# A change to a kernel

A Trainium2 kernel in Tile. Each change is traced through the code before it is run; then its result is given, and at the end why.

## The inputs

From the reference program:

~~~python
D_MODEL = 1024
BATCH = 1
SEQ = 1024
DEPTH = 1
HG_EXPAND = 128
HG_HEADS = D_MODEL // HG_EXPAND
HG_DK = HG_EXPAND
HG_DV = D_MODEL // HG_HEADS
HG_QK = HG_HEADS * HG_DK
HG_WIDTH = HG_HEADS * HG_DV
HG_CHUNK = 64
RET_HEADS = D_MODEL // 256
RET_DK = D_MODEL // RET_HEADS
RET_DV = 2 * RET_DK
RET_QK = RET_HEADS * RET_DK
RET_WIDTH = RET_HEADS * RET_DV
RET_CHUNK = 128
ROPE_BASE = 10000.0
D_FF = 4 * D_MODEL
DEEPNORM_ALPHA = (2 * DEPTH) ** 0.25
DEEPNORM_BETA = (8 * DEPTH) ** -0.25
LN_EPS = 1e-5
HEAD_NORM_EPS = 1e-6
ADA_SCALE = 0.1
IN_SIZES = (HG_QK, HG_QK, HG_WIDTH, HG_WIDTH,
            RET_QK, RET_QK, RET_WIDTH, RET_WIDTH,
            D_MODEL, D_MODEL)
IN_WIDTH = sum(IN_SIZES)
kernel_name = "hgrn2_retention_gated_hybrid_deepnorm_adaln"
_drawn_inputs = setup_inputs
def setup_inputs(seed: int = 0) -> dict:
    key = jax.random.key(seed)
    ks = jax.random.split(key, 20)
    f32 = jnp.float32
    def nrm(k, shape, scale):
        return jax.random.normal(k, shape, f32) * scale
    x = nrm(ks[0], (BATCH, SEQ, D_MODEL), 1.0)
    c = nrm(ks[1], (BATCH, D_MODEL), 1.0)
    positions = jnp.broadcast_to(jnp.arange(SEQ, dtype=jnp.int32), (BATCH, SEQ))
    lb_logits = nrm(ks[2], (DEPTH, HG_QK), 0.5)
    w_ada = nrm(ks[3], (DEPTH, D_MODEL, 6 * D_MODEL), ADA_SCALE * D_MODEL ** -0.5)
    b_ada = nrm(ks[4], (DEPTH, 6 * D_MODEL), 0.01)
    w_in = nrm(ks[5], (DEPTH, D_MODEL, IN_WIDTH), D_MODEL ** -0.5)
    w_pa = nrm(ks[6], (DEPTH, HG_WIDTH, D_MODEL), HG_WIDTH ** -0.5)
    w_pb = nrm(ks[7], (DEPTH, RET_WIDTH, D_MODEL), RET_WIDTH ** -0.5)
    w_o = nrm(ks[8], (DEPTH, D_MODEL, D_MODEL), DEEPNORM_BETA * D_MODEL ** -0.5)
    ln1_g = 1.0 + nrm(ks[9], (DEPTH, D_MODEL), 0.02)
    ln1_b = nrm(ks[10], (DEPTH, D_MODEL), 0.02)
    w_up = nrm(ks[11], (DEPTH, D_MODEL, D_FF), D_MODEL ** -0.5)
    b_up = nrm(ks[12], (DEPTH, D_FF), 0.02)
    w_down = nrm(ks[13], (DEPTH, D_FF, D_MODEL), DEEPNORM_BETA * D_FF ** -0.5)
    b_down = nrm(ks[14], (DEPTH, D_MODEL), 0.02)
    ln2_g = 1.0 + nrm(ks[15], (DEPTH, D_MODEL), 0.02)
    ln2_b = nrm(ks[16], (DEPTH, D_MODEL), 0.02)
    return {"x": x, "c": c, "positions": positions, "lb_logits": lb_logits,
            "w_ada": w_ada, "b_ada": b_ada, "w_in": w_in, "w_pa": w_pa, "w_pb": w_pb,
            "w_o": w_o, "ln1_g": ln1_g, "ln1_b": ln1_b, "w_up": w_up, "b_up": b_up,
            "w_down": w_down, "b_down": b_down, "ln2_g": ln2_g, "ln2_b": ln2_b}
def setup_inputs(seed=0):
    import zlib
    import numpy as np
    out = dict(_drawn_inputs(seed))
    spreads = {}
    factors = {'b_ada': 4.632,
     'ln1_g': 2.721,
     'ln1_b': 2.771,
     'b_up': 4.681,
     'b_down': 18.06,
     'ln2_g': 8.215,
     'ln2_b': 8.181}
    for name, (base, spread) in spreads.items():
        noise = np.random.default_rng([zlib.crc32(name.encode()), seed]).standard_normal(out[name].shape)
        drawn = base * np.exp(spread * noise) if base else spread * noise
        out[name] = __import__('jax').numpy.asarray(drawn.astype(out[name].dtype))
    for name, factor in factors.items():
        out[name] = (out[name] * factor).astype(out[name].dtype)
    return out
~~~

## The kernel

This version passes the check below. Parts that the changes do not touch are left out, as marked.

~~~python
import math
from contextlib import ExitStack
from itertools import chain
import numpy as np
import concourse.bass as bass
import concourse.tile as tile
from concourse import mybir
F32 = mybir.dt.float32
F32R = mybir.dt.float32r
I32 = mybir.dt.int32
U8 = mybir.dt.uint8
AF = mybir.ActivationFunctionType
# ... lines 13 to 15 left out
P = 128
# ... lines 17 to 65 left out
        half, quad = j // s % 4, j // (4 * s) == r // (2 * s)
# ... lines 67 to 70 left out
def weave(a, b, na, nb):
    da = db = False
    ia = ib = 0
    while not (da and db):
        if not da and (db or ia * nb <= ib * na):
            ia += 1
            da = next(a, a) is a
        elif not db:
            ib += 1
            db = next(b, b) is b
def drain(g):
    for _ in g:
        pass
# ... lines 84 to 87 left out
    def tile(self, shape, dtype=F32, **kw):
        n, size = math.prod(shape[1:]), 1 if dtype == U8 else 4
        full = -(-n * size // LINE) * LINE // size
        if full == n:
            return self.pool.tile(list(shape), dtype, **kw)
        t = self.pool.tile([shape[0], full], dtype, **kw)[:, :n]
        return t if len(shape) == 2 else t.rearrange("p (a b) -> p a b", a=shape[1])
class Trunk:
    def __init__(self, ctx, tc, ins, out):
        self.ctx, self.tc, self.nc, self.i, self.out = ctx, tc, tc.nc, ins, out
# ... lines 98 to 102 left out
    def tick(self, flush=False):
        for p in self.pend:
            p[0] -= 1
        while True:
            due = next((p for p in self.pend if flush or p[0] <= 0), None)
            if due is None:
                return
            self.pend.remove(due)
            due[1]()
    def uid(self, s):
        self.n += 1
        return f"{s}_{self.n}"
    def pool(self, name, side=None, stack=None, **kw):
        p = (stack or self.ctx).enter_context(self.tc.tile_pool(name=name, bufs=1, side=side, **kw))
        return p if kw else Pool(p)
    def ps(self, tag, shape=(P, 512)):
        bufs = {"d": 3, "a": 2, "b": 1, "c": 2}[tag]
        t = self.psum.tile([P, 512], F32, tag="ps_" + tag, bufs=bufs, name=self.uid("ps" + tag))
        return t[:shape[0], :shape[1]]
    def ut(self, dt=F32R, k=4):
        t = self.up.tile([P, 2048], dt, tag="U", bufs=N_LARGE, name=self.uid("U"))
        return t.rearrange("p (k t) -> p k t", k=k)
# ... lines 125 to 133 stand in the diff
        mm(out, wh, ul, start=False, stop=False, skip_group_check=more)
        return r, mm(out, wl, uh, start=False, stop=stop, skip_group_check=more)
    def pieces(self, w, r0, c0):
        return [w[r0 + 512 * i:r0 + 512 * i + 512, c0:c0 + 256].rearrange("(k p) c -> p k c", p=P) for i in (0, 1)]
    def spec_T(self, w, r0, c0, key, place=("w", "w")):
        tiles = []
        for t in (0, 1):
            ops = []
            for i in (0, 1):
                src = (lambda a, t=t: a[:, :, t * P:(t + 1) * P])
                ops.append(((lambda d, i=i: d.rearrange("p (k c) -> p k c", k=8)[:, 4 * i:4 * i + 4, :]), i, src))
            tiles.append((key + (t,), place[t], ops))
        return self.pieces(w, r0, c0), tiles
    def spec_N(self, w, r0, c0, key):
        tiles = [(key + (i,), "w", [((lambda d: d.rearrange("p (k c) -> p k c", k=4)), i, (lambda a: a))]) for i in (0, 1)]
        return self.pieces(w, r0, c0), tiles
# ... lines 150 to 155 left out
    def specs_S(self, groups):
        V = self.nc.vector
        out, blocks = [], []
        for w, c0, key, inter in groups:
# ... lines 160 to 166 left out
            blocks.append({
# ... lines 168 to 171 left out
                "S2": lambda r, blk=blk, both=both, st=st: both("S2", st["S1"], blk(r[0], 0), ALU.subtract),
                "S3": lambda r, blk=blk, both=both: both("S3", blk(r[0], 0), blk(r[0], 1), ALU.subtract),
                "S4": lambda r, blk=blk, both=both, st=st: both("S4", blk(r[1], 0), st["S2"], ALU.subtract)})
        for g, (w, c0, key, inter) in enumerate(groups):
# ... lines 176 to 183 left out
            out.append(("next", (nk + ("A12",), "s", blocks[g + 1]["A12"])))
            out.append(("here", tail[0]))
        return out
    def specs_N7(self, w, c0, key):
        V = self.nc.vector
        out, kept = [], {}
        pc = lambda i, q, c: w[512 * i + 256 * q:512 * i + 256 * q + 256, c0 + 512 * c:c0 + 512 * c + 512].rearrange("(k p) c -> p k c", p=P)
        def pair(a, b, op, to=None):
# ... lines 192 to 194 left out
        def s1(kk):
            def f(r):
                kept[kk] = pair(r[0][:, kk % 2], r[1][:, kk % 2], ALU.add)
                return kept[kk]
            return f
        makes = (("A12", ((1, 0),), lambda kk: lambda r: r[0][:, kk % 2]),
                 ("A11", ((0, 0),), lambda kk: lambda r: r[0][:, kk % 2]),
                 ("S1", ((0, 1), (1, 1)), s1),
                 ("S2", ((0, 0),), lambda kk: lambda r: pair(kept[kk], r[0][:, kk % 2], ALU.subtract, kept[kk])),
                 ("S4", ((1, 0),), lambda kk: lambda r: pair(r[0][:, kk % 2], kept[kk], ALU.subtract)),
                 ("S3", ((0, 0), (0, 1)), lambda kk: lambda r: pair(r[0][:, kk % 2], r[1][:, kk % 2], ALU.subtract)),
# ... lines 206 to 211 left out
    def build_stream(self, phases, early):
# ... lines 213 to 215 left out
        for phase, specs in enumerate(phases):
            base = 0
            for pcs, tiles in specs:
                if pcs in ("next", "here"):
                    b = base + (2 if pcs == "next" else 0)
# ... lines 221 to 247 left out
    def _split_to(self, n):
        while self.w_split < min(n, len(self.w_tiles)):
# ... lines 250 to 258 left out
            if place == "s":
                hi = self.sp.tile([P, 512], F32R, tag="bh", bufs=6, name=self.uid("bh"))
                lo = self.sp.tile([P, 512], F32R, tag="bl", bufs=6, name=self.uid("bl"))
                src = ops(raws)
                if len(src.shape) == 3:
                    hi, lo = (a.rearrange("p (k c) -> p k c", k=4) for a in (hi, lo))
                self.split(hi, lo, src)
                self.w_done[self.w_split] = (hi, lo)
                self.w_split += 1
                continue
            if place == "U":
                t = self.ut(k=2)
                hi, lo = t[:, 0], t[:, 1]
            else:
                hi = self.wp.tile([P, 1024], F32R, tag="wh", bufs=3, name=self.uid("wh"))
                lo = self.wp.tile([P, 1024], F32R, tag="wl", bufs=3, name=self.uid("wl"))
            for d, i, s in ops:
                self.split(d(hi), d(lo), s(raws[i]))
            self.w_done[self.w_split] = (hi, lo)
            self.w_split += 1
    def W(self, key, k=8, ahead=2):
# ... lines 280 to 286 left out
        hi, lo = r
        v = (lambda x: x.rearrange("p (k c) -> p k c", k=k))
        return v(hi), v(lo)
    def dense_T(self, wh, wl, half, rhs=None, tag="d"):
# ... lines 291 to 296 left out
    def pieces_T(self, wh, wl, half):
        pd = self.ps("d")
        for k in range(KT):
            uh, ul = self.ublk(k, half)
            self.mm3(pd, wh[:, k], wl[:, k], uh, ul, k == 0, k == KT - 1)
            if k in (1, 3, 5):
                yield
        return pd
    def combine(self, name, f):
        hi, lo = self.ut(), self.ut()
        self.cb[name] = (hi, lo)
        for j in (0, 2):
            self.split(hi[:, j:j + 2], lo[:, j:j + 2], f[:, j:j + 2])
            yield
    def combos(self, Bf, tiles):
        V = self.nc.vector
        def sub(out, a, b):
            for j in (0, 2):
                V.tensor_tensor(out[:, j:j + 2], a[:, j:j + 2], b[:, j:j + 2], op=ALU.subtract)
        t1 = Bf["B11"]
        sub(t1, Bf["B12"], t1)
        yield
        yield from self.combine("T1", t1)
        yield "T1"
# ... lines 321 to 324 left out
        yield
        yield from self.combine("T2", t2)
        yield from self.combine("T3", t3)
        t4 = tiles()
        for j in range(4):
            V.tensor_tensor(t4[j], Bf["B21"][:, j], t2[:, j], op=ALU.subtract)
        self.cb["T4"] = hi, lo = self.ut(), self.ut()
        for j in range(4):
            self.split(hi[:, j], lo[:, j], t4[j])
            if j % 2:
                yield
    def product(self, pd, key, name, cb, first):
        wh, wl = self.W(key + (name,), ahead=4)
        uh, ul = self.cb[cb]
        for k in range(4):
            self.mm3(pd, wh[:, k], wl[:, k], uh[:, k], ul[:, k], first and k == 0, k == 3, more=not first)
    def et(self):
        return self.ev.tile([P, 512], F32, tag="e", bufs=self.e_bufs, name=self.uid("e"))
    def keep(self, src):
        t = self.et()
        self.nc.scalar.activation(t, src, AF.Copy)
        return t
    def seven(self, groups):
        V = self.nc.vector
        Z = self.ps("c")
        self.product(Z, groups[0][0], "A12", "B21", True)
# ... lines 351 to 357 stand in the diff
            x1 = self.keep(X)
            put(0, 0, Z, x1)
            Y = self.ps("a")
            self.product(Y, key, "S1", "T1", True)
            x3 = self.keep(Y)
            yield
            self.product(X, key, "S2", "T2", False)
            x2 = self.keep(X)
            self.product(Y, key, "S4", "B22", False)
            put(0, 1, Y, x2)
            yield
            last = g + 1 == len(groups)
            if last:
                Z = self.ps("c")
                self.product(Z, key, "A22", "T4", True)
                z = self.keep(Z)
# ... lines 374 to 382 left out
            yield
    def natural(self, key, put):
        V = self.nc.vector
        Y, X = [self.ps(c) for c in "aacc"], [self.ps(c) for c in "dddb"]
        z, x2, p5 = [], [], []
        def add(bank, kept, t, c):
            V.tensor_tensor(kept, bank, kept, op=ALU.add)
            put(t, c, kept)
        for name, cb, banks, first in (("A12", "B21", Y, True), ("A11", "B11", X, True), ("S1", "T1", Y, True),
# ... lines 392 to 394 left out
            for kk in range(4):
# ... lines 396 to 399 left out
                yield
            for t in range(4):
                if name == "A12":
                    z.append(self.keep(Y[t]))
                elif name == "A11":
                    add(X[t], z[t], t, 0)
                elif name == "S1":
                    p5.append(self.keep(Y[t]))
                elif name == "S2":
                    x2.append(self.keep(X[t]))
                elif name == "S4":
                    add(Y[t], x2[t], 4 + t, 0)
                elif name == "S3":
# ... lines 413 to 419 left out
    def consts(self):
# ... lines 421 to 432 left out
        self.ident = self.cst[:, K_ID:K_ID + P]
# ... lines 434 to 440 left out
        nc.tensor.transpose(pc, crow, self.ident[:8, :8])
# ... lines 442 to 449 left out
    def columns(self):
        nc, cp = self.nc, self.cp
        pc = self.ps("c", (P, P))
        nc.tensor.transpose(pc, self.rows, self.ident)
        nc.vector.tensor_copy(self.cols, pc)
    def forget_bound(self):
# ... lines 456 to 459 left out
        nc.vector.tensor_tensor(e, l, l, op=ALU.subtract)
# ... lines 461 to 464 left out
        nc.vector.tensor_tensor(self.lb, e, e, op=ALU.subtract)
# ... lines 466 to 479 left out
    def start(self):
# ... lines 481 to 492 left out
        for gi, (k0, nk) in enumerate(groups):
# ... lines 494 to 508 left out
            elif gi == 2:
# ... lines 510 to 530 left out
        def turn(k, hf):
            gi, kk = where[k]
            xg = loads[gi][0]
            pt = self.ps("c")
            for t in range(4):
                nc.tensor.transpose(pt[:, t * P:(t + 1) * P], xg[4 * hf + t][:, kk * P:(kk + 1) * P], self.ident)
            u = Bf[blocks[2 * (k // 4) + hf]][:, k % 4]
            nc.scalar.activation(u, pt, AF.Identity,
# ... lines 539 to 541 left out
            self.split(uh, ul, u)
# ... lines 543 to 550 left out
        for k in range(KT):
# ... lines 552 to 563 left out
            if k >= 4 and k < 7:
                next(combos)
# ... lines 566 to 572 left out
    def start_end(self, banks, combos):
# ... lines 574 to 584 left out
        drain(combos)
    def use_gate(self, dst, silu):
        def use(m, half, src, bank):
# ... lines 588 to 594 left out
    def use_turned(self, dst):
        kept = {}
        def use(m, half, src, bank):
            if m == 0:
                kept[half] = src
# ... lines 600 to 602 left out
            pe, po = kept[half], src
# ... lines 604 to 608 left out
            V.tensor_tensor(t[0], t[0], t[2], op=ALU.subtract)
# ... lines 610 to 614 left out
    def reload(self):
        t = self.ut(F32)
        self.nc.sync.dma_start(t.rearrange("p k t -> p (k t)"), self.b12_d)
        yield from self.combine("B12", t)
    def h_dense(self, h):
# ... lines 620 to 623 left out
        yield from self.h_cols(p, "hq", hd)
        yield from self.h_cols(p, "hf", hd)
    def h_cols(self, p, what, hd):
# ... lines 627 to 632 left out
        elif what == "hf":
            s["f"] = self.hp.tile([P, T], F32, tag="f", bufs=2, name=self.uid("f"))
            s["k"] = self.hp.tile([P, T], F32, tag="k", bufs=2, name=self.uid("k"))
        for hf in (0, 1):
            sl = slice(hf * 512, hf * 512 + 512)
            pd = yield from self.pieces_T(wh, wl, hf)
            if what == "hf":
# ... lines 640 to 643 left out
                nc.scalar.activation(s["k"][:, sl], s["k"][:, sl], AF.Copy, scale=self.omlb[:, h:h + 1])
# ... lines 645 to 649 left out
            yield
# ... lines 651 to 655 left out
    def h_rec(self, p, hd):
# ... lines 657 to 661 left out
        V = nc.vector
        fv = f.rearrange("p (b two) -> p two b", two=2)
        V.tensor_tensor(q[:, 2], q[:, 1], fv[:, 1], op=ALU.mult)
        yield
# ... lines 666 to 670 left out
        for bk in range(4):
            pa = ps[bk].rearrange("p (c w b) -> p c w b", c=2, w=3)
            for c in (0, 1):
                n = 2 * bk + c
                r = nc.tensor.matmul(pa[:, c], k[:, n * P:(n + 1) * P], q[:, :, n * 64:(n + 1) * 64], start=True, stop=True)
                if n == 0:
                    self.tc.keep_in_program_order(r)
# ... lines 678 to 692 left out
        for ln, sz in enumerate(H_SIZES):
# ... lines 694 to 704 left out
            yield
            ps = banks()
            for bk in range(4):
                for c in (0, 1):
# ... lines 709 to 712 left out
                    if n == 0:
                        self.tc.keep_in_program_order(r)
# ... lines 715 to 726 left out
            yield
# ... lines 728 to 735 left out
        yield
        kt, g = [], []
        for hf, tag in ((0, "b"), (1, "a")):
            pb = self.ps(tag)
            for c in range(4):
                cs = slice(hf * 512 + c * P, hf * 512 + c * P + P)
                r = nc.tensor.transpose(pb[:, c * P:(c + 1) * P], k[:, cs], self.ident)
                if c == 0:
                    self.tc.keep_in_program_order(r)
            kt.append(self.hp.tile([P, 512], F32, tag="kt", bufs=2, name=self.uid("kt")))
            nc.scalar.activation(kt[hf], pb, AF.Copy)
            g.append(self.hp.tile([P, 512], F32, tag="g", bufs=3, name=self.uid("g")))
            nc.sync.dma_start(g[hf], self.hg_d[h][:, hf * 512:hf * 512 + 512])
        yield
        vn = lambda n: v[:, n, hd * P:(hd + 1) * P]
        states = [None]
        for hf, tag in ((0, "a"), (1, "c")):
            pu = self.ps(tag)
            for c in range(4 - hf):
                r = nc.tensor.matmul(pu[:, c * P:(c + 1) * P], kt[hf][:, c * P:(c + 1) * P], vn(4 * hf + c), start=True, stop=True)
                if c == 0:
                    self.tc.keep_in_program_order(r)
# ... lines 758 to 766 left out
            yield
        for hf, tag in ((0, "c"), (1, "a")):
            po = self.ps(tag)
            prev = None
            for c in range(4):
# ... lines 772 to 775 left out
                else:
                    self.tc.keep_in_program_order(r)
# ... lines 778 to 781 left out
            nc.scalar.activation(ob, po.rearrange("p (c e) -> p c e", c=4), AF.Copy)
            sq = self.hp.tile([P, 512], F32, tag="ot", bufs=2, name=self.uid("sq")).rearrange("p (c e) -> p c e", c=4)
# ... lines 784 to 787 left out
            self.later(2, lambda ob=ob, rs=rs: [nc.scalar.activation(ob[:, c], ob[:, c], AF.Copy, scale=rs[:, c:c + 1]) for c in range(4)])
            self.later(H_DEFER, lambda ob=ob, hf=hf: self.h_out(h, hf, ob, g[hf]))
            yield
# ... lines 791 to 795 left out
    def h_out(self, h, hf, ob, g):
        nc = self.nc
        pb = self.ps("b")
        for c in range(4):
            r = nc.tensor.transpose(pb[:, c * P:(c + 1) * P], ob[:, c, :], self.ident)
            if c == 0:
                self.tc.keep_in_program_order(r)
        ot = self.hp.tile([P, 512], F32, tag="ot", bufs=2, name=self.uid("ot"))
        nc.vector.tensor_tensor(ot, pb, g, op=ALU.mult)
        nc.gpsimd.dma_start(self.oh_d[h][:, hf * 512:hf * 512 + 512], ot)
    def h_head_rec(self, h):
        for _ in self.h_rec(h // 2, h % 2):
            self.tick()
            yield
        while h == HH - 1 and self.pend:
            self.tick()
            yield
    def gate_proj(self, what, dst, ms):
        nc = self.nc
        for m in ms:
            wh, wl = self.W((what, m // 2, m % 2))
            for hf in (0, 1):
                pd = yield from self.pieces_T(wh, wl, hf)
                sg = self.wp.tile([P, 512], F32, tag="gate", bufs=2, name=self.uid("gate"))
                nc.scalar.activation(sg, pd, AF.Sigmoid)
                nc.gpsimd.dma_start(dst[m][:, hf * 512:hf * 512 + 512], sg)
                yield
    def h_merge(self):
        nc = self.nc
        o = []
        for e in range(KT):
# ... lines 827 to 834 stand in the diff
            for hf in (0, 1):
                sl = slice(hf * 512, hf * 512 + 512)
                sg = self.wp.tile([P, 512], F32, tag="gate", bufs=2, name=self.uid("sga"))
                nc.sync.dma_start(sg, self.ga_d[m][:, sl])
                pd = self.dense_T(wh, wl, hf, rhs)
                nc.vector.tensor_tensor(sg, pd, sg, op=ALU.mult)
                nc.gpsimd.dma_start(self.y1_d[m][:, sl], sg)
                yield
    def rotary(self):
        nc = self.nc
        V = nc.vector
        MAG = 12582912.0
        TWO_PI = 2.0 * math.pi
        def parts(v, bits):
            out = []
            for b in bits:
                if b is None:
# ... lines 852 to 868 left out
        pin = self.tc.keep_in_program_order
        for s in range(T // W):
# ... lines 871 to 874 left out
            pin(V.tensor_copy(a, pi))
# ... lines 876 to 880 left out
            yield
            for c in q16[:2]:
                pin(V.tensor_scalar(y, m, sgn * c, None, op0=ALU.mult))
                reduce(y, n)
                V.tensor_tensor(a, a, y, op=ALU.add)
                yield
            pin(V.scalar_tensor_tensor(a, m, sgn * q16[2], a, op0=ALU.mult, op1=ALU.add))
# ... lines 888 to 893 left out
            yield
    def rt(self, tag, shape, bufs, dt=F32):
        pool = self.ra if tag in ("ot", "rg", "stat") else self.rp
        return pool.tile(list(shape), dt, tag="r_" + tag, bufs=bufs, name=self.uid(tag))
# ... lines 898 to 901 left out
    def r_qk(self, h):
# ... lines 903 to 907 left out
        for hf in (0, 1):
            for n in (2 * hf, 2 * hf + 1):
                pb = self.ps("a")
                for c in (0, 1):
                    for e in (0, 1):
                        cc = 2 * n + c
                        nc.tensor.transpose(pb[:, c * 256 + e * P:c * 256 + (e + 1) * P], k[:, e, cc * P:(cc + 1) * P], self.ident)
                self.split(nh[:, n], nl[:, n], pb)
                st["kn"].append(tuple(a[:, n].rearrange("p (c d) -> p c d", c=2) for a in (nh, nl)))
            self.r_scores(h, hf, q, k)
            yield
    def r_scores(self, h, hf, q, k):
# ... lines 920 to 929 left out
        sf = self.rt("t", (P, 4, P), 2)
        nc.vector.tensor_tensor(sf, pa.rearrange("p (c i) -> p c i", c=4),
                                self.cst[:, K_CAUSAL:K_CAUSAL + P].unsqueeze(1).to_broadcast([P, 4, P]), op=ALU.mult)
        sh, sl = self.rt("sh", (P, 4, P), 2, F32R), self.rt("sl", (P, 4, P), 2, F32R)
        self.split(sh, sl, sf)
        self.rst[h]["s"].append((sh, sl))
    def behind(self, a, b):
        self.tc.add_manual_dep(a.ins, b.ins.name, mybir.DependencyInfo(mybir.DependencyClass.NoSync, mybir.DependencyReason.DATA),
                               reason="accumulation groups of one bank in turn")
    def r_v(self, h, n):
        nc = self.nc
        v = self.rt("v", (P, 512), 3)
        nc.sync.dma_start(v, self.rv_d[n * P:(n + 1) * P, 512 * h:512 * h + 512])
        hi, lo = self.rt("vh", (P, 512), 2, F32R), self.rt("vl", (P, 512), 2, F32R)
        sc = self.cst[:, K_VSC + h * 8 + n:K_VSC + h * 8 + n + 1]
        nc.scalar.activation(hi, v, AF.Copy, scale=sc)
        nc.vector.scalar_tensor_tensor(lo, v, sc, hi.bitcast(F32), op0=ALU.mult, op1=ALU.subtract)
        return hi, lo
    def r_head(self, h):
        nc, V = self.nc, self.nc.vector
# ... lines 950 to 954 left out
        yield from self.r_qk(h)
# ... lines 956 to 958 left out
        for n in range(8):
# ... lines 960 to 965 left out
            if n < 7:
# ... lines 967 to 969 left out
                for e in (0, 1):
# ... lines 971 to 973 left out
                    ns.append(self.rt("g", (P, 512), 4))
                    nc.scalar.activation(ns[e], G[e], AF.Copy)
# ... lines 976 to 982 left out
            nc.scalar.activation(of, po, AF.Copy, scale=self.cst[:, K_OSC + h * 8 + n:K_OSC + h * 8 + n + 1])
            self.r_norm(h, n, of)
            self.tick()
            yield
    def r_norm(self, h, n, of):
        nc, V = self.nc, self.nc.vector
        stat = self.rt("stat", (P, 16), 4)
        b6, mv, rs = stat[:, 0:6], stat[:, 8:10], stat[:, 12:13]
        V.bn_stats(b6, of)
        V.bn_aggr(mv, b6)
        V.tensor_scalar(rs, mv[:, 1:2], HEAD_EPS, None, op0=ALU.add)
        nc.gpsimd.tensor_tensor(rs, rs, self.mhalf[:, :1], op=ALU.pow)
        self.later(2, lambda: V.tensor_scalar(of, of, mv[:, 0:1], rs, op0=ALU.subtract, op1=ALU.mult))
        rg = self.rt("rg", (P, 4, P), 2)
        nc.sync.dma_start(rg, self.rg_d[h].rearrange("(e p) t -> p e t", p=P)[:, :, n * P:(n + 1) * P])
        self.later(4, lambda: self.r_out(h, n, of, rg))
    def r_out(self, h, n, of, rg):
        nc = self.nc
# ... lines 1001 to 1007 stand in the diff
        ap = self.aw
        parts = [(s, g, q) for s, g in ADA_ORDER for q in range(4)]
        loaded = {}
        def load(n):
            s, g, q = parts[n]
            c0 = s * D + 256 * g
            t = loaded[n] = ap.tile([P, 2, 256], F32, tag="adw", bufs=2, name=self.uid("adw"))
            self.nc.sync.dma_start(t, self.i["w_ada"][256 * q:256 * q + 256, c0:c0 + 256].rearrange("(k p) c -> p k c", p=P))
        load(0)
        load(1)
        yield
        ends = None
        for n, (s, g, q) in enumerate(parts):
            if q == 0:
                acc = ap.tile([P, 256], F32, tag="adacc", bufs=2, name=self.uid("acc"))
            w = loaded.pop(n)
            for j in (0, 1):
                r = self.ada_step(acc, w[:, j], 2 * q + j, q + j == 0)
                if j == 0:
                    self.tc.keep_in_program_order(r)
# ... lines 1028 to 1033 left out
            yield
# ... lines 1035 to 1058 left out
        self.nc.vector.tensor_tensor(ya, src, gb, op=ALU.mult)
        self.nc.gpsimd.tensor_tensor(ya, ya, y1, op=ALU.add)
    def merge_seven(self):
        nc, V = self.nc, self.nc.vector
        ADD, SUB = ALU.add, ALU.subtract
# ... lines 1064 to 1076 left out
        def prepare(n):
            s, jj, p = seq[n]
            left, right = stages[s][p][:2]
            if p == 0:
                raws[jj] = self.W(("pb", s, jj), ahead=2)
            r = raws[jj]
            tmp = lambda: self.mp.tile([P, 2, 512], F32, tag="s1", bufs=2, name=self.uid("s1"))
            if left == "S1":
                src = s1[jj] = tmp()
                V.tensor_tensor(src, r[0], r[1], op=ADD)
            elif left == "S2":
                if jj % 2 == 0:
                    S2.append(self.ut(F32))
                src = s2(jj)
                V.tensor_tensor(src, s1[jj], r[2], op=SUB)
            elif left == "S4":
                src = s2(jj)
                V.tensor_tensor(src, r[0], src, op=SUB)
            elif left == "S3":
                src = tmp()
                V.tensor_tensor(src, r[1], r[2], op=SUB)
            else:
                src = r[0]
            wh, wl = (self.wp.tile([P, 2, 512], F32R, tag=t, bufs=3, name=self.uid(t)) for t in ("wh", "wl"))
            self.split(wh, wl, src)
            u = self.mp.tile([P, 4, 512], F32R, tag="mv", bufs=3, name=self.uid("mv"))
            src = B({"T1": "B11", "T2": "B11", "T3": "B12", "T4": "B21"}.get(right, right), jj)
            self.split(u[:, 0:2], u[:, 2:4], src)
            if right == "B11":
                V.tensor_tensor(src, B("B12", jj), src, op=SUB)
            elif right == "B21":
                V.tensor_tensor(B("B12", jj), B("B22", jj), B("B12", jj), op=SUB)
            elif right == "T1":
                V.tensor_tensor(src, B("B22", jj), src, op=SUB)
            elif right == "T2" and jj < 2:
                V.tensor_tensor(B("B21", jj), B("B21", jj), src, op=SUB)
            elif right == "T3" and jj < 2:
                V.tensor_tensor(B("B21", jj + 2), B("B21", jj + 2), B("B11", jj + 2), op=SUB)
            parts[n] = wh, wl, u
        def multiply(n):
            s, jj, p = seq[n]
            bank, first = stages[s][p][2:]
            if bank not in banks:
                banks[bank] = [self.ps(c) for c in {"X": "dddb", "Y": "aacc"}[bank]]
            elif first and jj == 0:
                banks[bank] = [self.ps(c) for c in "aacc"]
            wh, wl, u = parts.pop(n)
            for j in (0, 1):
                for c in range(4):
                    cs = slice(c * P, c * P + P)
                    self.mm3(banks[bank][c], wh[:, j, cs], wl[:, j, cs], u[:, j], u[:, 2 + j],
                             first and jj == 0 and j == 0, jj == 3 and j == 1, more=not first)
        def copy(q, half, bank):
            for c in range(4):
                nc.scalar.activation(self.y[q, half][:, c], banks[bank][c], AF.Copy)
        def add(q, half, bank):
            for c in range(4):
                ya = self.y[q, half][:, c]
                V.tensor_tensor(ya, ya, banks[bank][c], op=ADD)
        gates = []
        prepare(0)
        prepare(1)
        for n, (s, jj, p) in enumerate(seq):
            if n + 2 < len(seq):
                prepare(n + 2)
            multiply(n)
            if s == 0:
                self.tick()
                self.tick()
            if n == 1:
                self.tick(True)
# ... lines 1148 to 1156 left out
            bank = stages[s][p][2]
            if (s, p) == (0, 0):
                copy(0, 1, bank)
            elif (s, p) == (1, 0):
                copy(0, 0, bank)
# ... lines 1162 to 1165 left out
            elif (s, p) == (2, 0):
                copy(1, 0, bank)
            elif (s, p) == (2, 1):
                copy(0, 0, bank)
            elif (s, p) == (3, 0):
                add(0, 0, bank)
                gates += [(0, 0, c) for c in range(4)]
            elif (s, p) == (3, 1):
                add(1, 0, bank)
# ... lines 1175 to 1181 left out
        nc, V = self.nc, self.nc.vector
# ... lines 1183 to 1187 left out
    def out_proj(self, first):
        nc, V, i = self.nc, self.nc.vector, self.i
# ... lines 1190 to 1216 left out
        def y_parts(t):
            yh = self.wp.tile([P, 8, P], F32R, tag="wh", bufs=3, name=self.uid("yh"))
            yl = self.wp.tile([P, 8, P], F32R, tag="wl", bufs=3, name=self.uid("yl"))
            for q in (0, 1):
                ks = slice(4 * q, 4 * q + 4)
                self.split(yh[:, ks], yl[:, ks], self.y[q, t // 4][:, :, t % 4 * P:t % 4 * P + P])
# ... lines 1223 to 1226 left out
        for t in range(8):
# ... lines 1228 to 1234 left out
                cs = slice(ch * 512, ch * 512 + 512)
                po = self.ps("d" if t else "c")
                for k in range(KT):
                    self.mm3(po, yh[:, k], yl[:, k], self.wo[k][0][:, 0, cs], self.wo[k][1][:, 0, cs], k == 0, k == KT - 1)
                V.tensor_tensor(z[:, cs], po, g1[:, cs], op=ALU.mult)
                V.scalar_tensor_tensor(z[:, cs], xt[:, cs], ALPHA, z[:, cs], op0=ALU.mult, op1=ALU.add)
                V.bn_stats(stat[:, 6 * ch:6 * ch + 6], z[:, cs])
            mv, rs = self.norm_stats(stat)
            nm = stat[:, 24:25]
            V.scalar_tensor_tensor(nm, mv[:, 0:1], -1.0, rs, op0=ALU.mult, op1=ALU.mult)
            nc.scalar.activation(z, z, AF.Identity, scale=rs, bias=nm)
            if t < 6:
                x_rows(t + 2)
            self.tick()
            if t == 0:
                cf = coefs()
# ... lines 1251 to 1258 stand in the diff
        ts = slice(tl * P, (tl + 1) * P)
        if tl == 0:
            for q in (0, 1):
                self.u2f[f"B{q + 1}{hf + 1}"] = self.ut(F32)
# ... lines 1263 to 1269 stand in the diff
                                     scale=A[:, kk:kk + 1], bias=B[:, kk:kk + 1])
        zp = self.op.tile([P, D], F32, tag="zp", bufs=1, name=self.uid("zp"))
        V.tensor_tensor(zp, z, RA, op=ALU.mult)
        V.tensor_tensor(zp, zp, RB, op=ALU.add)
# ... lines 1274 to 1280 stand in the diff
            b = f"B{q + 1}{hf + 1}"
            yield from self.combine(b, self.u2f[b])
    def keep_h(self, j, name, t):
        self.nc.gpsimd.dma_start(self.h_d[j][name], t)
    def use_square(self, j, tile, last):
        V = self.nc.vector
        h = {}
        def use(m, half, src, bank):
            nc = self.nc
            i = 2 * j + m
            t = tile() if bank else src
            nc.scalar.activation(t, src, AF.Relu, bias=self.cols[:, B_UP + i:B_UP + i + 1])
            nc.scalar.activation(t, t, AF.Square)
            h[(half, m)] = t
            name = f"L{half + 1}{m + 1}"
            if name != "L21":
                self.keep_h(j, name, t)
            if name == "L21":
                h["S3"] = tile()
                V.tensor_tensor(h["S3"], h[(0, 0)], t, op=ALU.subtract)
                self.keep_h(j, "S3", h["S3"])
            elif name == "L22":
                s1, s2 = h[(1, 0)], tile()
                V.tensor_tensor(s1, s1, t, op=ALU.add)
                self.keep_h(j, "S1", s1)
                V.tensor_tensor(s2, s1, h[(0, 0)], op=ALU.subtract)
                self.keep_h(j, "S2", s2)
                h["S2"] = s2
            if (m, half) == last:
                s4 = tile()
                V.tensor_tensor(s4, h[(0, 1)], h["S2"], op=ALU.subtract)
                self.keep_h(j, "S4", s4)
# ... lines 1313 to 1325 stand in the diff
        banks = {"Y": [self.ps(c) for c in "aacc"], "X": [self.ps(c) for c in "dddb"]}
        J = FT // 2
        stages = ((("L12", "R21", "Y", True), ("L11", "R11", "X", True)),
                  (("S1", "T1", "Y", True), ("S2", "T2", "X", False)),
                  (("S4", "R22", "Y", False), ("S3", "T3", "X", False)),
                  (("L22", "T4", "X", False),))
        seq = [(s, j, p) for s, st in enumerate(stages) for j in range(J) for p in range(len(st))]
        t2 = [self.ut(F32) for _ in range(J // 4)]
        T2 = [t2[j // 4][:, j % 4] for j in range(J)]
        loaded, parts, raws = {}, {}, {}
        def load(n):
            s, j, p = seq[n]
            t = loaded[n] = self.hp.tile([P, 512], F32, tag="hr", bufs=4, name=self.uid("hr"))
            nc.sync.dma_start(t, self.h_d[j][stages[s][p][0]])
        def prepare(n):
            s, j, p = seq[n]
            left, right = stages[s][p][:2]
            if n + 3 < len(seq) and n + 3 not in loaded:
                load(n + 3)
            if p == 0 and s < 3:
                raws[j] = self.W(("dn", s, j))
            r = raws.get(j)
            tmp = lambda: self.hp.tile([P, 512], F32, tag="tf", bufs=2, name=self.uid("tf"))
            if right == "R21":
                src = r[0][:, 1]
            elif right == "R11":
                src = r[0][:, 0]
            elif right == "T1":
                src = self.t1 = tmp()
                V.tensor_tensor(src, r[0][:, 512:], r[0][:, :512], op=ALU.subtract)
            elif right == "T2":
                src = T2[j]
                V.tensor_tensor(src, r[1], self.t1, op=ALU.subtract)
            elif right == "R22":
                src = r[0][:, 1]
            elif right == "T3":
                src = tmp()
                V.tensor_tensor(src, r[0][:, 1], r[0][:, 0], op=ALU.subtract)
                V.tensor_tensor(T2[j], r[1], T2[j], op=ALU.subtract)
            else:
                src = T2[j]
            u = self.ut()
            self.split(u[:, 0], u[:, 1], loaded.pop(n))
            self.split(u[:, 2], u[:, 3], src)
            parts[n] = u
        def multiply(n, tts, last):
            s, j, p = seq[n]
            bank, first = stages[s][p][2:]
            u = parts[n]
            for tt in tts:
                ts = slice(tt * P, tt * P + P)
                self.mm3(banks[bank][tt], u[:, 0, ts], u[:, 1, ts], u[:, 2], u[:, 3], first and j == 0, j == J - 1,
# ... lines 1378 to 1380 left out
        lo, up = slice(0, 512), slice(512, 1024)
        consts = {}
        def first_part(t, cs, bank=None):
            z = rows[t][:, cs]
            V.tensor_tensor(z, z if bank is None else bank, consts["g2"][:, cs], op=ALU.mult)
            zp = fp.tile([P, 512], F32, tag="zp", bufs=3, name=self.uid("zp"))
            nc.sync.dma_start(zp, self.z2_d[t][:, cs])
            V.tensor_tensor(z, z, zp, op=ALU.add)
            V.bn_stats(stats[:, t, 6 * (cs.start // 512):6 * (cs.start // 512) + 6], z)
        def second_part(t):
            mv, rs = self.norm_stats(stats[:, t])
            for cs in (lo, up):
                z = rows[t][:, cs]
                V.scalar_tensor_tensor(z, z, mv[:, 0:1], consts["lg"][:, cs], op0=ALU.subtract, op1=ALU.mult)
                V.scalar_tensor_tensor(z, z, rs, consts["lb"][:, cs], op0=ALU.mult, op1=ALU.add)
                nc.sync.dma_start(self.out[t * P:(t + 1) * P, cs], z)
        def keep(bank, t, cs):
            nc.scalar.activation(rows[t][:, cs], bank, AF.Copy)
        def add(bank, t, cs):
            V.tensor_tensor(rows[t][:, cs], rows[t][:, cs], bank, op=ALU.add)
# ... lines 1401 to 1408 stand in the diff
                prepare(n + AHEAD)
            if n == 4:
                for name, ap in (("g2", self.g_d[S_GATE2]), ("lg", i["ln2_g"]), ("lb", i["ln2_b"])):
                    consts[name] = self.row(fp, ap, name)
            if later:
                later.pop(0)()
            if s == 3 and j >= J - DOWN_TAIL:
                if j == J - 1:
                    for tt in range(4):
                        for m in range(n - DOWN_TAIL + 1, n + 1):
                            multiply(m, (tt,), True)
                        first_part(4 + tt, lo, banks["X"][tt])
                        second_part(4 + tt)
                continue
            multiply(n, range(4), j == J - 1)
            if j < J - 1:
                continue
            for tt in range(4):
                X, Y = banks["X"][tt], banks["Y"][tt]
                if (s, p) == (0, 0):
                    keep(Y, tt, lo)
                elif (s, p) == (0, 1):
                    add(X, tt, lo)
                    later.append(lambda tt=tt: first_part(tt, lo))
                elif (s, p) == (1, 0):
                    keep(Y, 4 + tt, up)
                elif (s, p) == (1, 1):
                    keep(X, tt, up)
                elif (s, p) == (2, 0):
                    add(Y, tt, up)
                    later.append(lambda tt=tt: first_part(tt, up))
                elif (s, p) == (2, 1):
# ... lines 1441 to 1444 left out
def build(ctx, tc, ins, out):
    k = Trunk(ctx, tc, ins, out)
# ... lines 1447 to 1464 left out
    w_in = ins["w_in"]
    kept = []
    for p in range(4):
        kept.append((("hg", p), C_HG + 256 * p, k.use_gate(lambda m, p=p: k.hg_d[2 * p + m], True)))
# ... lines 1469 to 1475 left out
    kept += light[8:]
    del light[8:]
    for h in range(RH):
        kept.append((("rq", h), C_RQ + 256 * h, k.use_turned(k.rq_d[h])))
        kept.append(light.pop(0))
        kept.append((("rk", h), C_RK + 256 * h, k.use_turned(k.rk_d[h])))
        kept.append(light.pop(0))
    first = [k.spec_T(w_in, 0, C_GB + 256 * m, ("gb", m)) for m in (0, 1)]
    plain = []
    for p in range(4):
        q = k.spec_T(w_in, 0, C_HQ + 256 * p, ("hq", p), ("w" if p else "U", "w"))
        f = k.spec_T(w_in, 0, C_HF + 256 * p, ("hf", p))
        plain.append(k.in_turn(q, f))
    for m in (2, 3):
        plain.append(k.spec_T(w_in, 0, C_GB + 256 * m, ("gb", m)))
    for n in range(10 * RH):
        if n in PA_STEPS[::2]:
            m = PA_STEPS.index(n) // 2
            pcs, tiles = k.spec_T(ins["w_pa"], 0, 256 * (m // 2), ("pa", m // 2))
            plain.append((pcs, tiles[:1]) if m % 2 == 0 else ("again", tiles[1]))
    lo, up = slice(0, 512), slice(512, 1024)
    pb = lambda i, jj, cs: ins["w_pb"][1024 * i + 256 * jj:1024 * i + 256 * jj + 256, cs].rearrange("(k p) c -> p k c", p=P)
    wo = lambda kk: k.spec_1(ins["w_o"][kk * P:(kk + 1) * P, :], ("wo", kk), "U")
    for st, blocks in enumerate((((0, lo),), ((1, lo),), ((0, up), (1, up), (0, lo)), ((1, lo), (0, lo), (0, up)), ((1, up),))):
        for jj in range(4):
            plain.append(([pb(i, jj, cs) for i, cs in blocks], [(("pb", st, jj), "raw", None)]))
            if st == 4:
                plain += [wo(kk) for kk in ((0,), (1,), (2, 3), (4, 5, 6, 7))[jj]]
    plain.append(k.spec_T(ins["w_up"], 0, 0, ("up", 0)))
    ups = [(("up", j), k.use_square(j, k.et, (1, 0))) for j in range(1, 16)]
    rest = k.specs_S([(ins["w_up"], 256 * key[1], key, False) for key, _ in ups])
    wd = ins["w_down"]
    two = lambda j, cs: wd[256 * j:256 * j + 256, cs].rearrange("(k p) c -> p k c", p=P)
    for st in range(3):
        for j in range(FT // 2):
            pcs = {0: [two(j, lo)],
                   1: [wd[256 * j:256 * j + P, :], wd[256 * j + P:256 * j + 256, up]],
                   2: [two(j, up), wd[256 * j + P:256 * j + 256, lo]]}[st]
            rest.append((pcs, [(("dn", st, j), "raw", None)]))
    wide = [(("hi",), C_HI, k.put_rows(k.hi_d, 0)), (("rv", 0), C_RV, k.put_rows(k.rv_d, 0)),
# ... lines 1516 to 1519 left out
    sevens += k.specs_S([(w_in, c0, key, key[0] in ("rq", "rk")) for key, c0, _ in kept])
    k.build_stream([first, sevens, plain, rest], {("hq", 0, 0): 1})
    with ExitStack() as sb:
# ... lines 1523 to 1532 left out
        with ExitStack() as se:
# ... lines 1534 to 1538 left out
            with ExitStack() as st:
                k.rt_p = k.pool("rotparts", "left", st)
                rotary = k.rotary()
                for n, _ in enumerate(chain(*(k.natural(key, put) for key, _, put in wide))):
                    if n >= 20 and n % 4 == 1:
                        next(rotary)
                drain(rotary)
            k.aw = k.pool("ada", "left", se)
            ada = k.ada_rest()
            for n, _ in enumerate(k.seven([(key, use) for key, _, use in kept])):
                if n // 3 < len(kept) and kept[n // 3][0][0] not in ("rq", "rk"):
                    next(ada, None)
                    if n % 3 == 2:
                        next(ada, None)
            drain(ada)
# ... lines 1554 to 1557 left out
    with ExitStack() as s:
        k.hp = k.pool("h", "right", s)
        drain(k.reload())
# ... lines 1561 to 1569 left out
        fill = chain(*(k.h_dense(h) for h in range(HH)), gb)
        for _ in range(16 + H_LEAD):
            next(fill)
        for h in range(HH):
            rec = k.h_head_rec(h)
            for n in H_FILL:
                next(rec)
                for _ in range(n):
                    next(fill)
            for _ in rec:
                next(fill)
    k.rst = {}
    k.o, k.wo, k.u2f = {}, [], {}
    with ExitStack() as sr:
        k.ra = k.pool("ra", "right", sr)
        with ExitStack() as s:
            k.rp = k.pool("r", "right", s)
# ... lines 1587 to 1594 stand in the diff
                if n == 10 * RH - 2:
                    drain(merge)
                    for half in (1, 0):
                        k.o_load(0, half)
                        k.o_load(1, half)
            drain(heads)
        for h, half in ((2, 1), (2, 0), (3, 0)):
            k.o_load(h, half)
        k.yp = k.pool("y", "right", sr)
        with ExitStack() as s:
            k.mp = k.pool("m", "right", s)
            first = k.merge_seven()
# ... lines 1607 to 1612 stand in the diff
        k.s_bufs = 4
# ... lines 1614 to 1620 stand in the diff
        sw.close()
        k.hp = k.pool("hparts", "left")
        with ExitStack() as se:
            k.ev = k.pool("ev2", "left", se)
            k.e_bufs = 14
            up = k.seven(ups)
            next(up)
            drain(combos)
            drain(up)
    k.fp = k.pool("ffn", "left")
    k.down_seven()
_INS = ["x", "c", "positions", "lb_logits", "w_ada", "b_ada", "w_in", "w_pa", "w_pb", "w_o", "ln1_g", "ln1_b",
        "w_up", "b_up", "w_down", "b_down", "ln2_g", "ln2_b"]
def kernel(**inputs):
    import concourse.bacc as bacc
    from concourse.bass_utils import run_bass_kernel_spmd
    nc = bacc.Bacc("TRN2", target_bir_lowering=False, num_devices=1)
# ... lines 1638 to 1656 left out
~~~

## The check

Each version is built for the chip and then run in the instruction-level simulator with its race detector on. The run must end, and the outputs must be finite and agree with the reference within bounds. A version can fail by a data race, a semaphore race, a deadlock, NaN or inf, wrong values, a read of memory that it has not written, or a refusal by the build. The simulator fills memory that was never written with NaN and refuses most reads of bytes that still belong to an earlier tile. Tile gives a tile its slot at its first write; tiles of one tag take their slots in the order in which the code first writes them, while other ready work may be reordered; a deadlock over slots is found when the kernel is built.

## Change 1, to the kernel above

~~~diff
--- before.py
+++ after.py
@@ -125,9 +125,9 @@
     def ublk(self, k, half):
         hi, lo = self.cb[("B11", "B12", "B21", "B22")[2 * (k // 4) + half]]
         return hi[:, k % 4], lo[:, k % 4]
-    def split(self, hi, lo, src):
-        self.nc.scalar.activation(hi, src, AF.Copy)
-        self.nc.vector.tensor_tensor(lo, src, hi.bitcast(F32), op=ALU.subtract)
+    def split(self, hi, lo, src, pin=lambda r: r):
+        pin(self.nc.scalar.activation(hi, src, AF.Copy))
+        pin(self.nc.vector.tensor_tensor(lo, src, hi.bitcast(F32), op=ALU.subtract))
     def mm3(self, out, wh, wl, uh, ul, start, stop, more=False):
         mm = self.nc.tensor.matmul
         r = mm(out, wh, uh, start=start, stop=False, skip_group_check=more)
@@ -351,7 +351,7 @@
         for g, (key, use) in enumerate(groups):
             def put(m, half, bank, kept):
                 t = self.et()
-                V.tensor_tensor(t, bank, kept, op=ALU.add)
+                self.last_sum = V.tensor_tensor(t, bank, kept, op=ALU.add)
                 use(m, half, t, False)
             X = self.ps("d")
             self.product(X, key, "A11", "B11", True)
@@ -827,8 +827,9 @@
             t = self.wr.tile([P, 1024], F32, tag="raw", bufs=4, name=self.uid("ohr"))
             nc.sync.dma_start(t, self.oh_d[e])
             o.append(self.ut(k=2))
-            self.split(o[e][:, 0], o[e][:, 1], t)
-        yield
+            self.split(o[e][:, 0], o[e][:, 1], t, self.tc.keep_in_program_order)
+            if e % 2:
+                yield
         rhs = lambda k, half: (o[k][:, 0, half * 512:half * 512 + 512], o[k][:, 1, half * 512:half * 512 + 512])
         for m in range(KT):
             wh, wl = self.W(("pa", m // 2, m % 2))
@@ -1001,7 +1002,7 @@
         pb = self.ps("a")
         for e in range(4):
             nc.tensor.transpose(pb[:, e * P:(e + 1) * P], of[:, e * P:(e + 1) * P], self.ident)
-        ot = self.rt("ot", (P, 4, P), 2)
+        ot = self.rt("ot", (P, 4, P), 3)
         nc.vector.tensor_tensor(ot, pb.rearrange("p (e t) -> p e t", e=4), rg, op=ALU.mult)
         nc.gpsimd.dma_start(self.or_d[h].rearrange("(e p) t -> p e t", p=P)[:, :, n * P:(n + 1) * P], ot)
     def ada_rest(self):
@@ -1251,8 +1252,6 @@
             self.later(1, lambda t=t, z=z: self.out_second(t, z, *cf))
             if t == 6:
                 self._split_to(self.w_next + 1)
-        self.tick(True)
-        drain(self.u2)
     def out_second(self, t, z, A, B, RA, RB):
         nc, V = self.nc, self.nc.vector
         hf, tl = t // 4, t % 4
@@ -1263,7 +1262,9 @@
         for q in (0, 1):
             pt = self.ps("a")
             for k in range(4):
-                nc.tensor.transpose(pt[:, k * P:(k + 1) * P], z[:, (4 * q + k) * P:(4 * q + k + 1) * P], self.ident)
+                r = nc.tensor.transpose(pt[:, k * P:(k + 1) * P], z[:, (4 * q + k) * P:(4 * q + k + 1) * P], self.ident)
+                if t == 7 and k == 0:
+                    self.tc.keep_in_program_order(r)
             for k in range(4):
                 kk = 4 * q + k
                 nc.scalar.activation(self.u2f[f"B{q + 1}{hf + 1}"][:, k, ts], pt[:, k * P:(k + 1) * P], AF.Identity,
@@ -1274,7 +1275,7 @@
         nc.gpsimd.dma_start(self.z2_d[t], zp)
         if t == 3:
             self.u2 = self.second_parts(0)
-        elif t > 3:
+        if 3 <= t < 7:
             next(self.u2, None)
     def second_parts(self, hf):
         for q in (0, 1):
@@ -1313,13 +1314,15 @@
         return use
     def up_plain(self):
         wt = [self.W(("up", 0, t)) for t in (0, 1)]
-        places = iter("rrrgggr")
-        tile = lambda: (self.tp.tile([P, 512], F32, tag="relu", bufs=3, name=self.uid("relu")) if next(places) == "r" else
+        places = iter("grrrgrg")
+        tile = lambda: (self.tp.tile([P, 512], F32, tag="relu", bufs=4, name=self.uid("relu")) if next(places) == "r" else
                         self.wp.tile([P, 512], F32, tag="gate", bufs=2, name=self.uid("relu")))
         use = self.use_square(0, tile, (1, 1))
         for half in (0, 1):
             for m in (0, 1):
                 use(m, half, self.dense_T(*wt[m], half), True)
+                if (half, m) == (0, 0):
+                    yield
     def down_seven(self):
         nc, V, i = self.nc, self.nc.vector, self.i
         fp = self.fp
@@ -1401,8 +1404,11 @@
         AHEAD = 5
         for n in range(3):
             load(n)
-        for n in range(AHEAD):
+        for n in range(3):
             prepare(n)
+        with self.tc.issue_after(self.last_sum.ins):
+            for n in range(3, AHEAD):
+                prepare(n)
         later = []
         for n, (s, j, p) in enumerate(seq):
             if n + AHEAD < len(seq):
@@ -1587,8 +1593,9 @@
             k.r_of = k.ut(F32)
             merge, heads = k.h_merge(), chain(*(k.r_head(h) for h in range(RH)))
             weave(fill, (next(heads) for _ in (0, 1)), 6, 1)
-            next(merge)
             for n in range(2, 10 * RH):
+                if n < 6:
+                    next(merge)
                 next(heads)
                 if n in PA_STEPS:
                     next(merge)
@@ -1607,6 +1614,10 @@
         with ExitStack() as s:
             k.op = k.pool("op", "right", s)
             k.out_proj(first)
+            plain = k.up_plain()
+            next(plain)
+            k.tick(True)
+            drain(k.u2)
     with ExitStack() as sh:
         k.w_phase = 3
         k.sp = k.pool("s2", "right", sh)
@@ -1614,7 +1625,7 @@
         with ExitStack() as s:
             k.tp = k.pool("tf", "right", s)
             drain(k.second_parts(1))
-            k.up_plain()
+            drain(plain)
             combos = k.combos(k.u2f, lambda: [k.hp.tile([P, 512], F32, tag="hr", bufs=4, name=f"t4{j}") for j in range(4)])
             while next(combos) != "T1":
                 pass
~~~

### Trace

1. The diff in order.
 - `split` gains `pin`, identity by default; it wraps the ScalarE copy and the VectorE subtract.
 - `seven.put` stores its add as `self.last_sum`.
 - `h_merge` pins its eight splits and yields after e = 1, 3, 5, 7 instead of once. Tags "raw" (4) and "U".
 - `r_out`: tag r_ot grows from 2 to 3 slots in pool `ra`.
 - `out_proj` loses `self.tick(True)` and `drain(self.u2)`.
 - `out_second` pins two transposes at t = 7, and `next(self.u2)` moves to t = 3..6.
 - `up_plain` becomes a generator with places "grrrgrg" and relu bufs 4.
 - `down_seven` puts `prepare(3)` and `prepare(4)` under `issue_after(self.last_sum.ins)`.
 - The driver takes `next(merge)` at n = 2..5, and runs `next(plain)`, `k.tick(True)`, `drain(k.u2)` inside the op scope, then `drain(plain)` later.

2. `split`. Other callers pass three arguments, and `lambda r: r` leaves them unchanged. In `h_merge` the fourth is the bound `self.tc.keep_in_program_order`, which already takes instruction handles from matmuls and from `V.tensor_copy` in `rotary`. Operands are unchanged. The subtract reads `hi`, written by another engine; pinning adds order and removes no dependency.

3. `h_merge` trip counts. Before: one `next` ran e = 0..7. Now n = 2 gives e = 0,1; n = 3 gives 2,3; n = 4 gives 4,5; n = 5 gives 6,7. Do the matmuls ever see a short `o`? `rhs` reads `o[k]` for k = 0..7, but the `for m` loop is reached only after the fourth yield, so `o` has eight entries in any case. If PA_STEPS (left out) held a value under 6, the generator would merely advance sooner. At n = 10*RH-2 = 38, `drain(merge)` finishes it.

4. Can the pinned splits lock? Each waits for a raw slot, the DMA from `oh_d[e]`, and a U slot. Raw has 4 slots: a later e reuses an earlier e's, freed by that earlier e's two split ops, which are earlier in program order. The U slots come from the hgrn phase and the `gb` fill. `weave(fill, ...)` runs until both iterators end, so those users are earlier code. The o tiles are now interleaved with head steps 2..5. Some allocations in `r_qk` and `r_head` are left out; the printed parts use `rt`, from other pools. A waiting pinned split therefore waits on earlier work only. `oh_d` is written by `h_out`, flushed by `while h == HH - 1 and self.pend`, before this phase.

5. r_ot: one more 4*128*4 = 2048 B slot. It only relaxes the DMA-release wait. The pool total cannot be formed from the printed lines.

6. `second_parts(0)` holds two `combine` calls of two yields each: four steps. Nexts now come at t = 3, 4, 5, 6. At t = 3 the generator is created and stepped in one call, after both q loops wrote columns 384..511 of B11 and B21, so the source is complete. Steps: B11 j=0, B11 j=2, B21 j=0, B21 j=2. `out_second(t)` runs at the tick of loop t+1, so `out_second(6)` runs in loop 7. All four splits precede the end of `out_proj`.

7. Does the early half-0 projection read missing data? `ublk(k, 0)` gives B11 for k < 4 and B21 for k >= 4, both complete by step 6. It does not touch B12 or B22. `out_second(7)` still pends there, but it writes only `u2f["B12"]`, `u2f["B22"]`. It is flushed by `k.tick(True)` before the op pool closes, so `z` and `zp` are still live. `second_parts(1)` comes after that. `self.cb` therefore has every half before `drain(plain)` runs half 1.

8. U slots in `out_proj`. B21's hi/lo are first written in `out_second(5)`, loop 6, one loop earlier than before, while `wo` is still needed by loop 7. If no slot is free, this split waits for loop 7's matmuls. Do those need anything behind it? They need `y_parts(7)` in the "wh"/"wl" tags and a "d" bank, not U. The splits in `combine` are unpinned, so ready work can pass them, and no printed U tile of loop 7 sits behind B21's hi/lo. There is no cycle. B12f/B22f now come after B11's hi/lo; both live on, so the live set is the same.

9. Pinned transposes at t = 7 come after the half-0 matmuls in program order. Those need `("up",0,0..1)` weights, B11/B21 and a "d" bank; none depends on `out_second(7)`. The transposes take "a" banks. In this one psum pool, different tags never share a bank.

10. `W(("up", 0, t))` now runs before `k.w_phase = 3` and before pool "s2". With `ahead=2`, might it split an "s" tile into the closed pool? `build_stream` records phases, and "up 0" is the last entry of `plain`; `rest` is the next phase. The test of `w_phase` is in lines left out, so this cannot be settled. The weights asked for belong to the current phase, and the existing `_split_to(self.w_next + 1)` already splits ("up",0,0) there. Tags wh/wl have 3 slots: yh(7), up00, up01 fit.

11. `up_plain` tiles by hand. The calls: L11 g, L12 r, L21 r, S3 r, L22 g, S2 r, S4 g. Seven letters for seven calls, so `next(places)` never runs out. The first is "g", so `self.tp`, not yet opened, is not touched; the next call is after `k.tp` is set. Relu: L12, L21 (becoming S1), S3, S2 are four tiles in 4 slots. Gate: S4 is third and needs L11's slot or L22's. L11's last readers are S3, S2's subtract and the L11 DMA, all before S4's write. S4 = L12 - S2 reads two relu tiles, both live. L11 survives the op scope because `wp` closes only at `sw.close()`, after `drain(plain)`.

12. Space for relu: tp is 8 KiB beside s2 of 16 * 2 KiB = 32 KiB, after sr, with `yp` and `ra`, has closed. The same side held 32 KiB of `m` plus `ra` and `yp` before, so this fits.

13. `last_sum`. The last `put` of `seven(ups)` runs before `down_seven`. Edges go from later VectorE instructions of prepare(3), prepare(4) to an earlier VectorE one, so no backward cycle. "dn" tiles are "raw", so `W` adds DMA loads; data waits are still generated. prepare(0..2) keep U and hr order ahead of 3 and 4. Loads: `load(0..2)`, then n+3 in each prepare, unchanged by the with block.

14. Weighing: no printed line yields a wrong read, a short count or a cycle. The riskiest new access is the half-0 matmul reading `cb["B21"]` before the removed drain; the four nexts at `3 <= t < 7` close it. Left open are the unseen `w_phase` test and 2 KiB in `ra`. The forecast is that the version will pass.

Verdict before the run: it passes the check (chance of passing: 80 in 100).

### Result

The version passed the check.

## Why change 1 passed

A near version read memory that it had not written, or went out of bounds:

~~~text
RuntimeError: Attempt to read data for sbuf tensor U_2682_14102 (id: 2175) accessed memory that's potentially conflicting with
  - U_2529_12974 (line 92, 
~~~

From that version to this one:

~~~diff
--- before.py
+++ after.py
@@ -1276,5 +1276,5 @@
         if t == 3:
             self.u2 = self.second_parts(0)
-        elif t > 3:
+        if 3 <= t < 7:
             next(self.u2, None)
     def second_parts(self, hf):
~~~

The change moves the first part of the half-0 projection, m = 0, ahead of the flush. `out_proj` loses `self.tick(True)` and `drain(self.u2)`, and `next(plain)` now runs `self.dense_T(*wt[m], half)` for half 0, m = 0 before them; the `yield` leaves m = 1 to `drain(plain)`. Half 0 takes B11 and B21 through `ublk`, so all four steps of `second_parts(0)` must be issued by then. `combine` stores `self.cb[name]` before its first split, so the name exists even when the tile is half written.

`out_second(7)` still pends at that point, so only the calls up to t = 6 count. `if 3 <= t < 7` gives nexts at t = 3, 4, 5, 6: B11 j = 0, B11 j = 2, B21 j = 0, B21 j = 2.

The near version's `elif t > 3` gave only t = 4, 5, 6 in time. The fourth step, which writes `hi[:, 2:4]` and `lo[:, 2:4]` of B21, came after the matmuls of k = 6 and 7. Those bytes still belonged to the slot's earlier tile, which fits the message: a read of `U_2682_14102` conflicts with `U_2529_12974`. That `U_2682` is B21's hi or lo is likely; the message does not name it.

The old code was safe with `t > 3` because `tick(True)` and the drain preceded every projection. The rule, that the simulator refuses most reads of bytes that still belong to an earlier tile, comes from the check's text and the message; the step counts come from the code.

On a chip. No chip run of this version is shown, and a pass in the simulator leaves that open.

The trace in hindsight. The forecast was right. Step 6 decided it by counting four steps at t = 3..6, all before the end of `out_proj`, and step 7 matched them to the B11 and B21 reads of half 0. Step 14 named that same access and line as the riskiest.

Step 9 is too broad: only the half-0 matmuls of m = 0 come before the pinned transposes, since `if (half, m) == (0, 0)` yields and leaves those of m = 1 to `drain(plain)`. Step 7 says that `out_second(7)` writes only `u2f["B12"]` and `u2f["B22"]`; it also writes `zp` and `z2_d[7]`, which half 0 does not read. Neither slip changes the forecast. Step 4 (earlier U users), step 10 (the `w_phase` test), step 11 (`wp` closing at `sw.close()`), step 12 (the sizes of `s2` and `yp`) and step 13 (that prepare(0..2) keep the slot order) rest wholly or partly on left-out lines or a guess. The pass settles, for this build, that `ra` and `tp` fit and that the early `W(("up", 0, t))` and the `issue_after` edges cause no deadlock.

To carry over. When a consumer moves ahead of the call that drains a generator, count how many generator steps have been issued before its first read. A dictionary entry set before the writes does not show that the tile is complete.
